# A change to a kernel

A Trainium2 kernel in Tile. Each change is traced through the code before it is run; then its result is given, and at the end why.

## The inputs

From the reference program:

~~~python
D_MODEL = 1024
BATCH = 1
SEQ = 1024
DEPTH = 1
DEC_BATCH = 8
DEC_SEQ = 8
PAST_LEN = 512
PAGE_SIZE = 128
N_BRANCH = 4
MIX_W = D_MODEL // 4
SB_HEADS = 4
SB_HD = MIX_W // SB_HEADS
SB_BLOCK = 128
SB_BIAS_INIT = -7.0
CONV_W = 3
RW_HD = 64
RW_HEADS = MIX_W // RW_HD
RW_DECAY_LORA = 32
RW_A_LORA = 32
RW_G_LORA = 64
RW_COLS = 3 * MIX_W + RW_DECAY_LORA + RW_A_LORA + RW_G_LORA
RW_GN_EPS = 64e-5
CHUNK = 128
SGU_GROUPS = 4
SGU_GD = MIX_W // SGU_GROUPS
N_MEM = 256
X_HEADS = 4
X_HD = D_MODEL // X_HEADS
D_FF = 4 * D_MODEL
ALPHA = (2 * DEPTH) ** 0.25
BETA = (8 * DEPTH) ** -0.25
LN_EPS = 1e-5
OFF_B = 3 * MIX_W
OFF_C = 6 * MIX_W
OFF_D = OFF_C + RW_COLS
IN_COLS = OFF_D + 2 * MIX_W
kernel_name = 'stickbreak_conv_rwkv7_sgu_hybrid_step'
~~~

The reference program's inputs, by name, type and shape:

~~~text
x_prompt: float32 [1, 1024, 1024]
x_sample: float32 [8, 8, 1024]
mem_prompt: float32 [1, 256, 1024]
cache_k: float32 [1, 40, 128, 4, 64]
cache_v: float32 [1, 40, 128, 4, 64]
page_table: int32 [8, 4]
cache_mem_k: float32 [1, 8, 256, 4, 256]
cache_mem_v: float32 [1, 8, 256, 4, 256]
state_conv: float32 [1, 8, 2, 256]
state_wkv: float32 [1, 8, 4, 64, 64]
state_shift: float32 [1, 8, 896]
w_in: float32 [1, 1024, 2944]
sb_bias: float32 [1, 4]
w_gate: float32 [1, 1024, 4096]
b_gate: float32 [1, 4096]
w_branch: float32 [1, 4, 256, 1024]
w_o: float32 [1, 1024, 1024]
conv_w: float32 [1, 3, 256]
rw_mu: float32 [1, 896]
rw_w0: float32 [1, 256]
rw_w2: float32 [1, 32, 256]
rw_a0: float32 [1, 256]
rw_a2: float32 [1, 32, 256]
rw_g2: float32 [1, 64, 256]
rw_kk: float32 [1, 256]
rw_ka: float32 [1, 256]
rw_rk: float32 [1, 4, 64]
rw_gn_g: float32 [1, 256]
rw_gn_b: float32 [1, 256]
sgu_ln_g: float32 [1, 256]
sgu_ln_b: float32 [1, 256]
sgu_ws: float32 [1, 4, 128, 128]
sgu_b: float32 [1, 4, 128]
w_mq: float32 [1, 1024, 1024]
w_mk: float32 [1, 1024, 1024]
w_mv: float32 [1, 1024, 1024]
w_mo: float32 [1, 1024, 1024]
w_up: float32 [1, 1024, 4096]
w_down: float32 [1, 4096, 1024]
ln1_g: float32 [1, 1024]
ln1_b: float32 [1, 1024]
ln2_g: float32 [1, 1024]
ln2_b: float32 [1, 1024]
ln3_g: float32 [1, 1024]
ln3_b: float32 [1, 1024]
~~~

## The kernel

This version passes the check below. Parts that the changes do not touch are left out, as marked.

~~~python
from contextlib import ExitStack
import numpy as np
import concourse.bass as bass
import concourse.tile as tile
from concourse import mybir
F32 = mybir.dt.float32
F32R = mybir.dt.float32r
I32 = mybir.dt.int32
AF = mybir.ActivationFunctionType
ALU = mybir.AluOpType
AX = mybir.AxisListType
PSUM = bass.MemoryType.PSUM
DRAM = bass.MemoryType.DRAM
T = 1088
NP = 1024
CH = ((0, 384), (384, 384), (768, 320))
DEC = float(np.exp(-0.5))
ALPHA = float(2.0 ** 0.25)
C_BG, C_CONV, C_MU, C_W0, C_A0, C_KK, C_KA, C_RK, C_GNG, C_GNB, C_SB = 0, 32, 38, 45, 47, 49, 51, 53, 55, 57, 59
NVEC = 63
CTEMPS = 7
ABUFS = 4
EARLY, LATE = (1, 3), (2, 0)
HR = (slice(0, 64), slice(64, 128))
def sv(a, x):
    return a.rearrange("p (s x) -> p s x", x=x)
class Kern:
    def __init__(self, ctx, tc, I, O, dbg=None):
        self.ctx, self.tc, self.nc, self.I, self.O, self.dbg = ctx, tc, tc.nc, I, O, dbg
        self.wk2 = False
    def pool(self, name, bufs=1, **kw):
        if kw.get("space") is not DRAM:
            kw["reuse_waits"] = "tile"
        return self.tc.tile_pool(name=name, bufs=bufs, **kw)
    def g(self, name, shape=None, pool=None, dtype=F32):
        return (pool or self.gp).tile(shape or [128, 1152], dtype, name=name, tag="g")
    def mm_ps(self, name="mm"):
        self.mmi += 1
        return self.mmp[self.mmi % len(self.mmp)].tile([128, 512], F32, name=name, tag="mm")
    def wk_ps(self, name="wk", tag="wk"):
        return self.psw.tile([128, 512], F32, name=name, tag=tag, bufs=2 if tag == "wk" and self.wk2 else None)
    def act_tables(self, *after):
        ld = self.nc.scalar.preload_act_table_set("natural_log_exp_and_others")
        for a in after:
            self.tc.add_manual_dep(ld.ins, a.ins.name, mybir.DependencyInfo(mybir.DependencyClass.NoSync, mybir.DependencyReason.DATA),
                                   reason="the functions before it are in another set")
    def split_w(self, src, eng=None, pool=None):
# ... lines 48 to 53 left out
        raw = self.wraw.tile([128, 1024], F32, name="wraw", tag="raw")
        nc.sync.dma_start(raw, src)
        hi = ph.tile([128, 1024], F32R, name="whi", tag="hi")
        lo = pl.tile([128, 1024], F32R, name="wlo", tag="lo")
        nc.scalar.copy(hi, raw)
        (eng or self.lo_eng).tensor_sub(lo, raw, hi.bitcast(F32))
        return hi, lo
    def gemm_b(self, ps, n, w, x, kts=8, first=True, last=True):
        nc = self.nc
        steps = []
        for kt in range(kts):
            (wh, wl), (xh, xl) = w(kt), x(kt)
            steps += [(wh, xh), (wh, xl), (wl, xh)]
        for i, (a, b) in enumerate(steps):
            nc.tensor.matmul(ps[:, :n], a, b, start=first and i == 0, stop=last and i == len(steps) - 1)
    def gemm_a(self, ps, n, t, act, w, kts=8):
        nc = self.nc
        steps = []
        for kt in range(kts):
            ah, al = act(kt, t)
            wh, wl = w(kt)
            steps += [(ah, wh), (ah, wl)] if t == 8 else [(ah, wh), (al, wh), (ah, wl)]
        for i, (a, b) in enumerate(steps):
            nc.tensor.matmul(ps[:, :n], a, b, start=i == 0, stop=i == len(steps) - 1)
    @staticmethod
    def chunk_act(hi, lo):
        def f(kt, t):
            c, o = (2, 256) if t == 8 else (t // 3, (t % 3) * 128)
            return hi[c][:, kt, o:o + 128], (None if t == 8 else lo[c][:, kt, o:o + 128])
        return f
    def split_act(self, ps, hi, lo, c, kt, off, n):
        nc = self.nc
        nc.scalar.copy(hi[c][:, kt, off:off + n], ps)
        nc.vector.tensor_sub(lo[c][:, kt, off:off + n], ps, hi[c][:, kt, off:off + n].bitcast(F32))
        e = off + n
        if c == 2 and e == 320:
            nc.vector.tensor_copy(hi[2][:, kt, 320:384], lo[2][:, kt, 256:320].bitcast(F32))
    def run(self):
        tc, nc, I, O = self.tc, self.nc, self.I, self.O
# ... lines 93 to 100 left out
        ident = self.ident = const.tile([128, 128], F32, name="ident")
        vec = self.vec = const.tile([128, NVEC], F32, name="vec")
        eps = self.eps = const.tile([128, 4], F32, name="eps")
# ... lines 104 to 111 left out
        self.hC = self.dr.tile([128, 7, 1097], F32, name="hC")
        self.hD = self.dr.tile([128, 9, 512], F32, name="hD")
        self.qk = self.dr.tile([4, 128, T], F32, name="qk")
        self.vA = self.dr.tile([2, 128, 1152], F32, name="vA")
        self.br = [self.dr.tile([2, 128, T], F32, name=f"br{i}") for i in range(4)]
        self.early = {i: self.dr.tile([8, 128, T], F32, name=f"gate{i}") for i in EARLY}
        self.mkv = self.dr.tile([2, 128, 2048], F32, name="mkv")
        self.bonus = self.dr.tile([128, 2, T], F32, name="bonus")
        self.x1d = self.dr.tile([9, 128, 1024], F32, name="x1d")
# ... lines 121 to 124 left out
        cc = s_c.enter_context(self.pool("cC", side="right"))
        self.psw = s_c.enter_context(self.pool("psc", 1, space=PSUM))
# ... lines 127 to 141 left out
        self.psw = s_a.enter_context(self.pool("psA", 1, space=PSUM))
# ... lines 143 to 164 left out
        self.psw = s_m.enter_context(self.pool("psg", 3, space=PSUM))
# ... lines 166 to 169 left out
        self.psw = ctx.enter_context(self.pool("psw2", 4, space=PSUM))
        self.rest(act, w)
    def load_x(self, c):
        nc, I = self.nc, self.I
        n = CH[c][1]
        for k in range(8):
            rv = self.ct("xraw").rearrange("p r n -> p (r n)")[:, :n]
            nc.sync.dma_start(rv, I[f"x{c}"][:, k, :])
            nc.scalar.copy(self.xhi[c][:, k, :n], rv)
            nc.vector.tensor_sub(self.xlo[c][:, k, :n], rv, self.xhi[c][:, k, :n].bitcast(F32))
        if c == 2:
            nc.vector.tensor_copy(self.xhi[2][:, :, 320:384], self.xlo[2][:, :, 256:320].bitcast(F32))
    def h_tile(self, src, chunks=(0, 1, 2), w=None):
        hi, lo = w or self.split_w(src)
        for c in chunks:
            c0, n = CH[c]
            ps = self.mm_ps()
            self.gemm_b(ps, n, lambda kt: (hi[:, kt * 128:kt * 128 + 128], lo[:, kt * 128:kt * 128 + 128]),
                        lambda kt: (self.xhi[c][:, kt, :n], self.xlo[c][:, kt, :n]))
            yield c, c0, n, ps
    def h_a(self):
        nc, I, O = self.nc, self.I, self.O
# ... lines 192 to 215 left out
        for pr in range(2):
            nc.gpsimd.dma_start(self.vA[pr], st[pr].rearrange("p a b -> p (a b)"))
            nc.gpsimd.dma_start(O["v"][pr], st[pr].rearrange("p a b -> p (a b)"))
    def sb_chunk(self, ps, w, bias, carry, mask):
        nc = self.nc
        z, e = (self.ab.tile([128, 512], F32, name=x, tag=x) for x in ("z", "e"))
# ... lines 222 to 232 left out
        nc.vector.tensor_tensor_scan(rev, rev, rev, carry if carry is not None else 0.0, op0=ALU.add, op1=ALU.max)
# ... lines 234 to 236 left out
    def transpose_sb(self, blocks):
        nc = self.nc
        dst = self.ab.tile([128, 4, 128], F32, name="wT", tag="wT")
        nb, rows = len(blocks), blocks[0].shape[-1]
        ps = self.psw.tile([128, 512], F32, name="wtp", tag="wtp", bufs=1)
        for j, b in enumerate(blocks):
            nc.tensor.transpose(ps[:rows, j * 128:j * 128 + 128], b, self.ident)
        nc.vector.tensor_copy(dst[:rows, :nb, :], ps[:rows, :nb * 128].rearrange("p (j q) -> p j q", q=128))
        return dst
    def branch_a(self, ca):
        nc, I = self.nc, self.I
        am = ca.tile([128, 518], F32, name="am")
        nc.sync.dma_start(am, I["amask"])
        pt = ca.tile([128, 40], I32, name="pt")
        nc.sync.dma_start(pt, I["page_table"])
        ptf = ca.tile([128, 40], F32, name="ptf")
# ... lines 253 to 255 left out
        rows = ca.tile([128, 40], I32, name="rows")
        nc.vector.tensor_copy(rows, ptf)
        own = []
        for pr in range(2):
            qs = ca.tile([128, 64], F32, name="qs", tag="qs", bufs=2)
            nc.sync.dma_start(qs, self.qk[pr][:, NP:T])
            qb = ca.tile([128, 4, 4, 16], F32, name=f"qb{pr}")
# ... lines 263 to 266 left out
            kv = ca.tile([128, 192], F32, name=f"kv{pr}")
            nc.sync.dma_start(kv[:, 0:64], self.qk[2 + pr][:, NP:T])
            nc.sync.dma_start(kv[0:64, 64:192], self.vA[pr][0:64, NP:1152])
            qc = ca.tile([128, 8, 16], F32, name=f"qc{pr}")
# ... lines 271 to 273 left out
        bias = ca.tile([128, 1], F32, name="sbb")
# ... lines 275 to 277 left out
        wP = ca.tile([128, 4, 8, 2, 16], F32, name="wP")
        for pr in range(2):
# ... lines 280 to 282 left out
            kT, v = self.gp.tile([128, NP], F32, name="kT", tag="kT"), self.gp.tile([128, 8, 128], F32, name="v", tag="v")
            nc.sync.dma_start(kT, self.qk[2 + pr][:, 0:NP])
            nc.sync.dma_start(v.rearrange("p a b -> p (a b)"), self.vA[pr][:, 0:NP])
            for i4 in range(2):
                qT = self.gp.tile([128, 512], F32, name="qT", tag="qT")
                nc.sync.dma_start(qT, self.qk[pr][:, i4 * 512:i4 * 512 + 512])
                yo = self.ab.tile([128, 4, 128], F32, name="yo", tag="yo", bufs=1)
                for i in range(4 * i4, 4 * i4 + 4):
# ... lines 291 to 293 left out
                    for o in range(i // 4 * 512, -1, -512):
                        w = min(512, n - o)
                        zps = [self.psw.tile([128, 512], F32, name="z", tag="z", bufs=1) for _ in range(2)]
                        for hh in range(2):
                            nc.tensor.matmul(zps[hh][:, :w], qT[HR[hh], i % 4 * 128:i % 4 * 128 + 128], kT[HR[hh], o:o + w], start=True, stop=True)
                        for hh in range(2):
# ... lines 300 to 302 left out
                            wT = self.ab.tile([128, 4, 128], F32, name="wT", tag="wT")
# ... lines 304 to 309 left out
                yT = self.ab.tile([128, 512], F32, name="wT", tag="wT")
                nc.vector.tensor_copy(yT, self.transpose_sb([yo[:, j, :] for j in range(4)]))
                nc.gpsimd.dma_start(self.br[0][pr, :, i4 * 512:i4 * 512 + 512], yT)
    def transpose_sb(self, blocks):
        ps = self.psw.tile([128, 512], F32, name="wtp", tag="wtp", bufs=1)
        for j, b in enumerate(blocks):
            self.nc.tensor.transpose(ps[:b.shape[-1], j * 128:j * 128 + 128], b, self.ident)
        return ps
    def gather(self, t, src, rows, j):
        self.nc.gpsimd.indirect_dma_start(t, None, src, bass.IndirectOffsetOnAxis(ap=rows[:, j:j + 1], axis=0))
    def sample_a(self, s4, own, bias, am, rows, wP):
        nc, I = self.nc, self.I
        zp = self.psw.tile([128, 512], F32, name="zp", tag="d", bufs=1)
        q32 = lambda pr, s: own[pr][0][:, 2 * s4 + s // 2, 2 * (s % 2):2 * (s % 2) + 2, :].rearrange("p a b -> p (a b)")
        for p in range(2):
            for j in range(4):
                for s in (2 * p, 2 * p + 1):
                    kp = self.ab.tile([128, 256], F32, name="kp", tag="kp", bufs=3)
# ... lines 328 to 333 left out
        for pr in range(2):
            nc.tensor.matmul(zo[64 * pr:64 * pr + 64, 0:64], own[pr][2][:, 64 * s4:64 * s4 + 64], own[pr][1][:, 0:64], start=True, stop=True)
        m0 = 256 + 128 * s4
        wo, S = self.sb_chunk(zo[:, 0:64], 64, bias, None, (0, 64, am[:, m0:m0 + 64], am[:, m0 + 64:m0 + 128]))
# ... lines 338 to 340 left out
        dst = wP.rearrange("p u a s r -> p (u a) s r").rearrange("p (c t) s r -> p c (t s) r", t=2)
        for par in range(2):
            nc.vector.tensor_copy(dst[:, :, 3 * par, :], src[:, :, par, :])
        wTo = self.ab.tile([64, 128], F32, name="wTo", tag="yos", bufs=2)
        nc.vector.tensor_copy(wTo, self.transpose_sb([wo[:, 0:64]])[0:64, 0:128])
        y = self.psw.tile([128, 512], F32, name="ysp", tag="d", bufs=1)
        for pr in range(2):
            nc.tensor.matmul(y[64 * pr:64 * pr + 64, 0:128], wTo[:, 64 * pr:64 * pr + 64], own[pr][1][0:64, 64:192], start=True, stop=False)
        for s in range(4):
            vp = self.ab.tile([128, 4, 256], F32, name="vp", tag="vp", bufs=1)
# ... lines 351 to 356 left out
        ys = self.ab.tile([128, 128], F32, name="ys", tag="yos", bufs=2)
        nc.vector.tensor_copy(ys, y[:, 0:128])
        ps = self.transpose_sb([ys])
        yo = self.ab.tile([128, 64], F32, name="yos", tag="yos", bufs=2)
        for hh in range(2):
            nc.vector.tensor_copy(sv(yo[HR[hh]], 8), ps[HR[hh], 0:128].rearrange("p (s h q) -> p s h q", h=2, q=8)[:, :, hh, :])
        nc.gpsimd.dma_start(self.br[0][:, :, NP + 32 * s4:NP + 32 * s4 + 32].rearrange("r p n -> p r n"), yo.rearrange("p (r n) -> p r n", r=2))
    def branch_b(self):
        nc, I, O, db = self.nc, self.I, self.O, self.db
        for pr in range(2):
# ... lines 367 to 370 left out
            stc = self.sm.tile([128, 16], F32, name="stc", tag="stc")
# ... lines 372 to 382 left out
            cv = self.sm.tile([128, 9, 2], F32, name="cv", tag="cv")
# ... lines 384 to 398 left out
    def h_d(self):
        nc, I = self.nc, self.I
        for half in range(2):
            w = [self.split_w(I["w_d"][half * 2 + j]) for j in range(2)]
            wd = lambda kt: tuple(a[:, (kt % 4) * 256:(kt % 4) * 256 + 256] for a in w[kt // 4])
            for t0 in (0, 4, 8):
# ... lines 405 to 415 left out
                P = 128 if t0 < 8 else 64
                nc.gpsimd.dma_start(self.hD[:P, t0:t0 + nt, half * 256:half * 256 + 256], st[:P, :nt])
    def branch_d(self, dp):
        nc, I, O = self.nc, self.I, self.O
        gb = dp.tile([128, 2, 256], F32, name="sgln")
        nc.sync.dma_start(gb.rearrange("p a b -> p (a b)"), I["sgu_ln"])
        sb = dp.tile([128, 8], F32, name="sgub")
        nc.sync.dma_start(sb, I["sgu_b"])
        ws = dp.tile([128, 4, 128], F32, name="ws")
        nc.sync.dma_start(ws.rearrange("p a b -> p (a b)"), I["sgu_ws"])
        w8 = dp.tile([64, 4, 64], F32, name="ws8")
        nc.sync.dma_start(w8.rearrange("p a b -> p (a b)"), I["sgu_ws8"])
        tm = dp.tile([128, 192], F32, name="tmask")
# ... lines 429 to 431 left out
        for t0, nt in ((0, 4), (4, 4), (8, 1)):
            P, w, b0 = (128, ws, 0) if t0 < 8 else (64, w8, 4)
            u, v = (dp.tile([128, 4, 256], F32, name=x, tag=x) for x in ("du", "dv"))
# ... lines 435 to 443 left out
            for g in range(4):
                e = slice(64 * g, 64 * g + 64)
                ps = self.psw.tile([128, 512], F32, name="dg", tag="d", bufs=1)
# ... lines 447 to 449 left out
            for pr in range(2):
                ps = self.psw.tile([128, 512], F32, name="dtr", tag="d", bufs=1)
# ... lines 452 to 454 left out
                yT = dp.tile([128, 512], F32, name="yTD", tag="yTD")
                nc.scalar.copy(yT[:, :n], ps[:, :n])
                nc.gpsimd.dma_start(self.br[3][pr, :, t0 * 128:t0 * 128 + n], yT[:, :n])
    def layer_norm(self, d, P, n, g, b):
        nc = self.nc
        ng = (n + 511) // 512
        st = self.sm.tile([128, 2, 6], F32, name="bn", tag="bn")
        for i in range(ng):
            nc.vector.bn_stats(st[:P, i, :], d[:, i * 512:min(n, i * 512 + 512)])
        mv = self.sm.tile([128, 2], F32, name="mv", tag="bnmv")
        nc.vector.bn_aggr(mv[:P], st[:P, :ng, :])
        rs = self.sm.tile([128, 3], F32, name="rs", tag="bnrs")
# ... lines 467 to 472 left out
    def ct(self, name, tag="t"):
        return self.tp.tile([128, 2, 264], F32, name=name, tag=tag, bufs=CTEMPS if tag == "t" else 4)
    def cf(self, name, n, tag="t"):
        return self.ct(name, tag).rearrange("p r n -> p (r n)")[:, :2 * n].rearrange("p (r n) -> p r n", n=n)
    def h_c(self, cc):
        nc, I, O = self.nc, self.I, self.O
        sh0 = cc.tile([128, 56], F32, name="sh0")
        shn = cc.tile([128, 7, 9], F32, name="shn")
        nc.sync.dma_start(sh0, I["shift0"])
        st, w = {}, {}
        def head(m):
            st[m] = t = self.g("stC", pool=self.db)
            nc.vector.memset(t[:, 0:1], 0.0)
            nc.vector.tensor_copy(sv(t[:, 1025:1097], 9)[:, :, 0:1], sh0[:, 8 * m:8 * m + 8].rearrange("p (s x) -> p s x", x=1))
        def part(m, chunks):
            smp = sv(st[m][:, 1025:1097], 9)
            for c, c0, n, ps in self.h_tile(None, chunks, w[m]):
                k = min(n, NP - c0)
                nc.scalar.copy(st[m][:, 1 + c0:1 + c0 + k], ps[:, :k])
                if k < n:
                    nc.scalar.copy(smp[:, :, 1:9], sv(ps[:, k:n], 8))
        def tail(m):
            nc.vector.tensor_copy(shn[:, m, 0:1], st[m][:, 1024:1025])
            nc.vector.tensor_copy(shn[:, m, 1:9].rearrange("p (s x) -> p s x", x=1), sv(st[m][:, 1025:1097], 9)[:, :, 8:9])
            nc.gpsimd.dma_start(self.hC[:, m], st[m][:, :1097])
# ... lines 498 to 513 left out
    def branch_c(self, cc):
        nc, I, O = self.nc, self.I, self.O
        vec = self.vec
        self.cc = cc
        cm = self.cm = cc.tile([128, 648], F32, name="cmask")
        self.lw = cc.tile([128, 256], F32, name="lw")
        self.smask = cc.tile([128, 320], F32, name="smask")
        self.omu = cc.tile([128, 7], F32, name="omu")
# ... lines 522 to 525 left out
        self.S = [cc.tile([128, 2, 2, 64], F32, name=f"S{i}") for i in range(2)]
# ... lines 527 to 529 left out
        TT = self.TT = cc.tile([128, 8, 128], F32, name="TT")
# ... lines 531 to 548 left out
        for hh in range(2):
            nc.gpsimd.dma_start(O["p_wkv"][HR[hh]], self.S[0][HR[hh], :, hh, :])
    def c_pre(self, c):
        nc, vec, cc = self.nc, self.vec, self.cc
        smp = c == 4
        n, x, o, w = (64, 8, 1025, 72) if smp else (256, 64, 256 * c, 257)
        ns = n // x
        V = lambda q, pr: vec[:, q + pr:q + pr + 1]
# ... lines 557 to 559 left out
        def shifted(m, k, name, tag="t"):
            raw, xs = self.ct("raw"), self.cf(name, n, tag)
            nc.sync.dma_start(raw[:, :k, :w], self.hC[:, m:m + k, o:o + w])
            for i in range(k):
                mu, om = vec[:, C_MU + m + i:C_MU + m + i + 1], self.omu[:, m + i:m + i + 1]
                if smp:
                    cur, prev, out = sv(raw[:, i, 0:72], 9)[:, :, 1:9], sv(raw[:, i, 0:72], 9)[:, :, 0:8], sv(xs[:, i], 8)
                else:
                    cur, prev, out = raw[:, i, 1:n + 1], raw[:, i, 0:n], xs[:, i]
                nc.scalar.mul(out, prev, mu)
                nc.vector.scalar_tensor_tensor(out, cur, om, out, op0=ALU.mult, op1=ALU.add)
            return xs
        def headsum(a):
            ps = self.wk_ps("hs")
            nc.tensor.matmul(ps[:, :2 * n].rearrange("p (r n) -> p r n", n=n), self.bones, a, start=True, stop=True)
            return ps[:, :2 * n].rearrange("p (r n) -> p r n", n=n)
        xl = shifted(6, 1, "xl")[:, 0]
        tl = d["tl"] = cc.tile([128, 256], F32, name="tl", tag="tl", bufs=3)
# ... lines 578 to 581 left out
        for rows, dst, b in ((slice(0, 32), sg, C_W0), (slice(32, 64), a, C_A0)):
# ... lines 583 to 589 left out
        for pr in range(2):
            nc.vector.tensor_tensor_scan(sg[:, pr], self.smask[:, 256:320] if smp else self.smask[:, 0:256], sg[:, pr], 0.0, op0=ALU.mult, op1=ALU.add)
        Pp = flat(self.ct("Pp"))[:, :2 * ns * (x + 1)].rearrange("p (s x) -> p s x", x=x + 1)
        pc = d["pc"] = cc.tile([128, 2, 8], F32, name="pc", tag="pc", bufs=2)
# ... lines 594 to 598 left out
        else:
# ... lines 600 to 605 left out
            nc.gpsimd.tensor_copy(pc[:, :, 4:5], m4[:, :, 0:1])
        nc.scalar.activation(pc[:, :, 0:8 if smp else 5], pc[:, :, 0:8 if smp else 5], AF.Exp, scale=-DEC)
        nc.scalar.activation(sx, Pp[:, :, 1:x + 1], AF.Exp, scale=DEC)
        nc.scalar.activation(Pp, Pp, AF.Exp, scale=-DEC)
        Pi = sg
        kk, rn = self.cf("kkv", n), self.cf("rn", n)
        for pr in range(2):
            nc.scalar.mul(kk[:, pr], k[:, pr], V(C_KK, pr))
        nc.scalar.activation(rn, kk, AF.Square)
        ps = headsum(rn)
        nc.vector.tensor_scalar(rn, ps, 1e-24, None, op0=ALU.max)
        self.rsqrt(rn, self.cf("rs", n), kk, nc.gpsimd)
        at, bh, kh, v = (self.cf(q, n, "v") for q in ("at", "bh", "kh", "v"))
        rt = flat(cc.tile([128, 2, 256], F32, name="rt", tag="rt", bufs=2))[:, :2 * n].rearrange("p (r n) -> p r n", n=n)
        nc.vector.scalar_tensor_tensor(by(at), by(kk), -1.0, Pp[:, :, 0:x], op0=ALU.mult, op1=ALU.mult)
        nc.gpsimd.tensor_mul(bh, kk, a)
        nc.vector.tensor_mul(bh, bh, Pi)
        for pr in range(2):
            nc.vector.tensor_scalar(a[:, pr], a[:, pr], 1.0, V(C_KA, pr), op0=ALU.subtract, op1=ALU.mult)
        nc.vector.scalar_tensor_tensor(k, a, 1.0, k, op0=ALU.add, op1=ALU.mult)
        nc.gpsimd.tensor_mul(kh, k, Pi)
        r = shifted(0, 2, "xr")
        nc.vector.tensor_mul(by(rt), by(r), Pp[:, :, 1:x + 1])
        for pr in range(2):
            nc.vector.scalar_tensor_tensor(r[:, pr], r[:, pr], V(C_RK, pr), k[:, pr], op0=ALU.mult, op1=ALU.mult)
        raw = self.ct("raw")
        nc.sync.dma_start(raw[:, :, :w], self.hC[:, 4:6, o:o + w])
        for i in range(2):
            mu, om = vec[:, C_MU + 4 + i:C_MU + 5 + i], self.omu[:, 4 + i:5 + i]
            if smp:
                cur, prev, out = sv(raw[:, i, 0:72], 9)[:, :, 1:9], sv(raw[:, i, 0:72], 9)[:, :, 0:8], sv(v[:, i], 8)
            else:
# ... lines 638 to 641 left out
        nc.vector.tensor_mul(r, ps, v)
        c0 = NP if smp else 256 * c
        nc.gpsimd.dma_start(self.bonus[:, :, c0:c0 + n], r)
        d.update(at=at, bh=bh, kh=kh, v=v, rt=rt)
        return d
    def rsqrt(self, s, r, out, eng=None):
        nc = self.nc
        eng = eng or nc.vector
        nc.scalar.activation(r, s, AF.Ln)
        nc.scalar.activation(r, r, AF.Exp, scale=-0.5)
        nc.vector.tensor_mul(s, s, r)
        eng.tensor_mul(out, out, r)
        nc.vector.tensor_mul(s, s, r)
        nc.vector.tensor_scalar(s, s, -0.5, 1.5, op0=ALU.mult, op1=ALU.add)
        nc.vector.tensor_mul(out, out, s)
    def c_blocks(self, d):
        nc, cm, cc = self.nc, self.cm, self.cc
        smp = d["c"] == 4
        nblk, nb = (1, 64) if smp else (2, 128)
        at, bh, kh, rt, v = (d[q] for q in ("at", "bh", "kh", "rt", "v"))
        tok = d["tok"] = cc.tile([128, 4, 3, 128], F32, name="tok", tag="tok", bufs=2)
        Mrb = d["Mrb"] = cc.tile([128, 4, 2, 128], F32, name="Mrb", tag="Mrb", bufs=2)
        X = d["X"] = cc.tile([128, 4, 2, 2, 64], F32, name="X", tag="X", bufs=2)
        Y = d["Y"] = cc.tile([128, 2, 256], F32, name="Y", tag="Y", bufs=2)
        L = d["L"] = cc.tile([128, 4, 2, 128], F32, name="L", tag="L", bufs=2)
        if smp:
            nc.gpsimd.memset(L, 0.0)
        lt, le = (cm[:64, 512:576], cm[:64, 576:640]) if smp else (cm[:, 128:256], cm[:, 256:384])
        lte = cm[:64, 512:640].rearrange("p (m t) -> p m t", t=64) if smp else cm[:, 128:384].rearrange("p (m t) -> p m t", t=128)
        for pr in range(2):
            for b in range(nblk):
                pb, cs = 2 * pr + b, slice(128 * b, 128 * b + nb)
                ps = self.wk_ps("tk")
                for i, s in enumerate((at, bh, kh, v)):
                    nc.tensor.transpose(ps[:nb, i * 128:i * 128 + 128], s[:, pr, cs], self.ident)
                nc.scalar.copy(tok[:nb, pb].rearrange("p k f -> p (k f)"), ps[:nb, 128:512])
                nc.scalar.copy(X[:nb, pb, :, 1, :], ps[:nb, 0:128].rearrange("p (h i) -> p h i", h=2))
                g = self.psw.tile([128, 2, 4, 128], F32, name="gr", tag="gr")
                for j, (p, q) in enumerate(((bh, at), (kh, at), (kh, rt), (bh, rt))):
                    for hh in range(2):
                        nc.tensor.matmul(g[:nb, hh, j, :nb], p[HR[hh], pr, cs], q[HR[hh], pr, cs], start=True, stop=True)
                m2 = lambda m: m[:, None, :].to_broadcast([nb, 2, nb])
                lm = cc.tile([128, 2, 2, 128], F32, name="lm", tag="lm", bufs=2)
                nc.vector.tensor_mul(L[:nb, pb, :, :nb], g[:nb, :, 0, :nb], m2(lt))
                nc.vector.tensor_mul(lm[:nb, :, :, :nb], g[:nb, :, 1:3, :nb], lte[:, None].to_broadcast([nb, 2, 2, nb]))
                nc.vector.tensor_mul(Mrb[:nb, pb, :, :nb], g[:nb, :, 3, :nb], m2(le))
                xy = self.wk_ps("xy")
                vtok = tok[:nb, pb, 2]
                for hh in range(2):
                    nc.tensor.matmul(xy[:nb, HR[hh]], lm[:nb, hh, 0, :nb], vtok[:, HR[hh]], start=True, stop=True)
                for hh in range(2):
                    nc.tensor.matmul(xy[HR[hh], 128:128 + nb], vtok[:, HR[hh]], lm[:nb, hh, 1, :nb], start=True, stop=True)
                nc.scalar.copy(X[:nb, pb, :, 0, :], xy[:nb, 0:128].rearrange("p (h i) -> p h i", h=2))
                nc.scalar.copy(Y[:, pr, cs], xy[:, 128:128 + nb])
    def c_solve(self, d):
        nc, cc, c = self.nc, self.cc, d["c"]
        L = d["L"]
        Ld = self.dr.tile([4, 8, 32, 32], F32, name="Ld", tag=f"Ld{c}")
        Li = cc.tile([128, 32, 32], F32, name="Li", tag="Li")
        Ti = cc.tile([128, 8, 32], F32, name="Ti", tag="Ti")
        tp = cc.tile([128, 8, 32], F32, name="tpr", tag="tpr")
        for q in range(4):
            nc.sync.dma_start(Ld[q].rearrange("i s t -> s i t"), L[32 * q:32 * q + 32, :, :, 32 * q:32 * q + 32].rearrange("s b h t -> s (b h) t"))
        for e in range(4):
            nc.sync.dma_start(Li[32 * e:32 * e + 32], Ld.rearrange("q i s t -> (q i) s t"))
        if c < 4:
            Lf = L.rearrange("p b h t -> p (b h) t")
            nc.gpsimd.tensor_mul(Lf, Lf, self.cm[:, None, 384:512].to_broadcast([128, 8, 128]))
# ... lines 710 to 712 left out
        for t in range(1, 32):
            h = t // 4 + 1
            tv = tf[:, :h * (t + 1)].rearrange("p (a s) -> p a s", s=t + 1)
            nc.vector.tensor_mul(tv, Ti[:, 0:h, 0:t + 1], Li[:, 0:t + 1, t:t + 1].rearrange("p s o -> p o s").to_broadcast([128, h, t + 1]))
            nc.vector.tensor_reduce(Ti[:, 0:h, t:t + 1], tv, axis=AX.X, op=ALU.add)
        Td = self.dr.tile([4, 8, 8, 4, 32], F32, name="Td", tag=f"Td{c}")
        for e in range(4):
            nc.sync.dma_start(Td[:, :, :, e, :].rearrange("q i l t -> (q i) l t"), Ti[32 * e:32 * e + 32])
        TT = self.TT
        for q in range(4):
            nc.sync.dma_start(TT[32 * q:32 * q + 32, :, 32 * q:32 * q + 32], Td[q].rearrange("i l e t -> (l e) i t"))
    def c_uw(self, d):
        nc, cc = self.nc, self.cc
        smp = d["c"] == 4
        nblk, nb = (1, 64) if smp else (2, 128)
        TT, X, L = self.TT, d["X"], d["L"]
        WT = d["WT"] = cc.tile([128, 2, 256], F32, name="WT", tag="WT")
        work = [(pr, b, 2 * pr + b) for pr in range(2) for b in range(nblk)]
        if not smp:
            for pr, b, pb in work:
                p1 = self.wk_ps("u1")
                for hh in range(2):
                    nc.tensor.matmul(p1[:, hh * 128:hh * 128 + 128], TT[:, 2 * pb + hh, :], X[:, pb, hh].rearrange("p k f -> p (k f)"), start=True, stop=True)
                e1 = cc.tile([128, 2, 128], F32, name="e1", tag="e1")
                nc.scalar.copy(e1.rearrange("p h f -> p (h f)"), p1[:, 0:256])
                p2 = self.wk_ps("u2")
                for hh in range(2):
                    nc.tensor.matmul(p2[:, hh * 128:hh * 128 + 128], L[:, pb, hh, :], e1[:, hh, :], start=True, stop=True)
                xv = X[:, pb].rearrange("p h k f -> p (h k f)")
                nc.vector.tensor_add(xv, xv, p2[:, 0:256])
        for pr, b, pb in work:
            cs = slice(128 * b, 128 * b + nb)
            ps = self.wk_ps("uw")
            for hh in range(2):
                nc.tensor.matmul(ps[:nb, HR[hh]], TT[:nb, 2 * pb + hh, :nb], X[:nb, pb, hh, 0, :], start=True, stop=True)
            for hh in range(2):
                nc.tensor.matmul(ps[HR[hh], 128:128 + nb], X[:nb, pb, hh, 1, :], TT[:nb, 2 * pb + hh, :nb], start=True, stop=True)
            nc.scalar.copy(X[:nb, pb, :, 0, :], ps[:nb, 0:128].rearrange("p (h i) -> p h i", h=2))
            nc.scalar.copy(WT[:, pr, cs], ps[:, 128:128 + nb])
    def c_chain(self, d):
        nc, cc = self.nc, self.cc
        cols = lambda pr: slice(64 * pr, 64 * pr + 64)
        wide = lambda pr: slice(128 * pr, 128 * pr + 128)
        tok, Mrb, WT, rt, Y, pc = (d[q] for q in ("tok", "Mrb", "WT", "rt", "Y", "pc"))
        U = d["X"].rearrange("p (r b) h k i -> p b r h k i", b=2)
        flat = lambda a: a.rearrange("p h i -> p (h i)")
        S, S2 = self.S
        for hh in range(2):
            nc.vector.tensor_mul(S2[HR[hh], :, hh, :], S[HR[hh], :, hh, :], pc[HR[hh], :, 4:5].to_broadcast([64, 2, 64]))
        S, S2 = S2, S
        for kx in range(4):
            b, q, ts = kx // 2, HR[kx % 2], slice(64 * kx, 64 * kx + 64)
            SA = cc.tile([128, 2, 2, 64], F32, name="SA", tag="SA", bufs=2)
            st = self.psa.tile([128, 2, 512], F32, name="st", tag="st")
            yps, sn = st[:, 0, 256:384], st[:, 1, 0:256]
            for pr in range(2):
                nc.tensor.matmul(st[q, 0, wide(pr)], WT[:, pr, ts], flat(S[:, pr]), start=True, stop=True)
            nc.vector.tensor_add(SA[q], st[q, 0, 0:256].rearrange("p (r h i) -> p r h i", r=2, h=2), U[q, b, :, :, 0, :])
            tmp = cc.tile([128, 2, 64], F32, name="tmpS", tag="tmpS")
            for hh in range(2):
                nc.gpsimd.tensor_mul(tmp[HR[hh]], S[HR[hh], :, hh, :], pc[HR[hh], :, kx:kx + 1].to_broadcast([64, 2, 64]))
            for pr in range(2):
                nc.tensor.matmul(sn[:, wide(pr)], tok[q, 2 * pr + b, 1], tok[q, 2 * pr + b, 2], start=pr == 0, stop=False)
            for pr in range(2):
                nc.tensor.matmul(yps[:, cols(pr)], flat(S[:, pr]), rt[:, pr, ts], start=pr == 0, stop=False)
            for pr in range(2):
                nc.tensor.matmul(sn[:, wide(pr)], tok[q, 2 * pr + b, 0], flat(SA[q, pr]), start=False, stop=pr == 1)
            for pr in range(2):
                for hh in range(2):
                    nc.vector.scalar_tensor_tensor(S2[HR[hh], pr, hh, :], sn[HR[hh], 128 * pr + 64 * hh:128 * pr + 64 * hh + 64], pc[HR[hh], pr, kx:kx + 1],
                                                   tmp[HR[hh], pr, :], op0=ALU.mult, op1=ALU.add)
            for pr in range(2):
                for hh in range(2):
                    nc.tensor.matmul(yps[HR[hh], cols(pr)], SA[q, pr, hh, :], Mrb[q, 2 * pr + b, hh, q], start=False, stop=pr == 1)
            nc.vector.tensor_add(Y[:, :, ts], Y[:, :, ts], yps.rearrange("p (r t) -> p r t", t=64))
            S, S2 = S2, S
        self.S = [S, S2]
    def c_sample(self, d):
        nc, I, O, cm, cc = self.nc, self.I, self.O, self.cm, self.cc
        tok, Mrb, X, WT, rt, Y, pc = (d[q] for q in ("tok", "Mrb", "X", "WT", "rt", "Y", "pc"))
        for pr in range(2):
            S0, wx = self.ct("S0").rearrange("p r n -> p (r n)")[:, 0:512].rearrange("p (s i) -> p s i", i=64), \
# ... lines 795 to 800 left out
            st = self.psa.tile([128, 2, 512], F32, name="sas", tag="st")
            snp = self.psw.tile([128, 2, 4, 128], F32, name="snp", tag="gr")[:, 0].rearrange("p a b -> p (a b)")
            SA = cc.tile([128, 128], F32, name="SAs", tag="SA", bufs=2)
            for hh in range(2):
                R = HR[hh]
                for s in range(8):
                    nc.tensor.matmul(st[0:64, hh, 0:64], wx[R, 64 * s:64 * s + 64], S0[R, s, :], start=s == 0, stop=s == 7)
                    nc.tensor.matmul(yps[R, 8 * s:8 * s + 8], S0[R, s, :], rt[R, pr, 8 * s:8 * s + 8], start=s == 0, stop=s == 7)
                nc.vector.tensor_add(SA[0:64, R], st[0:64, hh, 0:64], X[0:64, 2 * pr, hh, 0, :])
                nc.tensor.matmul(ym[R, 0:64], SA[0:64, R], Mrb[0:64, 2 * pr, hh, 0:64], start=True, stop=True)
                for i, (src, lh) in enumerate(((SA[0:64, R], tok[0:64, 2 * pr, 0, R]), (tok[0:64, 2 * pr, 2, R], tok[0:64, 2 * pr, 1, R]))):
                    ex = self.ct("ex").rearrange("p r n -> p (r n)")[0:64, 0:512]
                    nc.vector.tensor_mul(ex.rearrange("p (s e) -> p s e", e=64), src[:, None, :].to_broadcast([64, 8, 64]),
                                         cm[0:64, 640:648, None].to_broadcast([64, 8, 64]))
                    nc.tensor.matmul(snp[R], lh, ex, start=i == 0, stop=i == 1)
            nc.vector.tensor_add(S0, S0, snp.rearrange("p (s i) -> p s i", i=64))
            nc.vector.tensor_mul(S0, S0, pc[:, pr, :, None].to_broadcast([128, 8, 64]))
            nc.gpsimd.dma_start(O["s_wkv"][pr], S0.rearrange("p s i -> p (s i)"))
            for p in (yps, ym):
                nc.vector.tensor_add(Y[:, pr, 0:64], Y[:, pr, 0:64], p[:, 0:64])
    def c_norm(self, d):
        nc, vec, cc, n = self.nc, self.vec, self.cc, d["n"]
        V = lambda q, pr: vec[:, q + pr:q + pr + 1]
        c0 = NP if d["c"] == 4 else 256 * d["c"]
        Y = d["Y"][:, :, :n]
        q, q2 = (cc.tile([128, 2, 2, 128], F32, name=x, tag="lm", bufs=2).rearrange("p a b c -> p (a b c)")[:, :2 * n]
                 .rearrange("p (r n) -> p r n", n=n) for x in ("gnq", "gnr"))
        bo = cc.tile([128, 2, 256], F32, name="bor", tag="bor")[:, :, :n]
        nc.sync.dma_start(bo, self.bonus[:, :, c0:c0 + n])
        ps = self.wk_ps("gn")
        pv = ps[:, :2 * n].rearrange("p (r n) -> p r n", n=n)
        nc.tensor.matmul(pv, self.bones, Y, start=True, stop=True)
        nc.vector.scalar_tensor_tensor(Y, pv, -1.0 / 64, Y, op0=ALU.mult, op1=ALU.add)
        nc.scalar.activation(q, Y, AF.Square)
        ps = self.wk_ps("gn")
        pv = ps[:, :2 * n].rearrange("p (r n) -> p r n", n=n)
        nc.tensor.matmul(pv, self.bones, q, start=True, stop=True)
        nc.vector.tensor_scalar(q, pv, 1.0 / 64, 64e-5, op0=ALU.mult, op1=ALU.add)
        self.rsqrt(q, q2, Y)
        for pr in range(2):
            nc.scalar.activation(Y[:, pr], Y[:, pr], AF.Identity, scale=V(C_GNG, pr), bias=V(C_GNB, pr))
        nc.gpsimd.tensor_add(Y, Y, bo)
        ps = self.wk_ps("gt")
        for pr in range(2):
            nc.tensor.matmul(ps[:, pr * n:pr * n + n], self.lw[64:128, 128 * pr:128 * pr + 128], d["tl"][64:128, :n], start=True, stop=True)
        nc.vector.tensor_mul(Y, Y, ps[:, :2 * n].rearrange("p (r n) -> p r n", n=n))
        nc.gpsimd.dma_start(self.br[2][:, :, c0:c0 + n].rearrange("r p n -> p r n"), Y)
    def mem_kv(self, mp):
        nc, I, O = self.nc, self.I, self.O
        mh, ml = [], []
        for j in range(2):
            raw = self.wraw.tile([128, 1024], F32, name="mraw", tag="raw")
            nc.sync.dma_start(raw, I["memT"][j])
            h = mp.tile([128, 4, 256], F32R, name=f"memh{j}")
            l = mp.tile([128, 4, 256], F32R, name=f"meml{j}")
# ... lines 856 to 861 left out
        for m in range(16):
# ... lines 863 to 865 left out
            st = mp.tile([128, 256], F32, name="mst", tag="mst", bufs=2)
# ... lines 867 to 870 left out
            else:
# ... lines 872 to 875 left out
                st = mp.tile([128, 256], F32, name="mst", tag="mst", bufs=2)
# ... lines 877 to 882 left out
    def load_br(self, pool, i):
        nc = self.nc
        bh = [self.g("bhi", pool=pool, dtype=F32R) for _ in range(2)]
        bl = [self.g("blo", pool=pool, dtype=F32R) for _ in range(2)]
        for c, (c0, n) in enumerate(CH):
            raw = self.wraw.tile([128, 1024], F32, name="braw", tag="raw")
            rv = raw[:, :2 * n].rearrange("p (k n) -> p k n", n=n)
            nc.sync.dma_start(rv, self.br[i][:, :, c0:c0 + n].rearrange("k p n -> p k n"))
            for k in range(2):
                nc.scalar.copy(bh[k][:, c0:c0 + n], rv[:, k, :])
                nc.vector.tensor_sub(bl[k][:, c0:c0 + n], rv[:, k, :], bh[k][:, c0:c0 + n].bitcast(F32))
        return bh, bl
    def gate_w(self, i, m):
        nc, I = self.nc, self.I
        w = self.split_w(I["w_gate"][8 * i + m])
        raw = self.wraw.tile([128, 1024], F32, name="pwr", tag="raw")[:, :256]
        nc.sync.dma_start(raw, I["w_br"][i, m])
        ph = self.pw.tile([128, 256], F32R, name="pwh", tag="pwh", bufs=2)
        pl = self.pw.tile([128, 256], F32R, name="pwl", tag="pwl", bufs=2)
        nc.scalar.copy(ph, raw)
        nc.vector.tensor_sub(pl, raw, ph.bitcast(F32))
        return w, (ph, pl)
    def gate_tile(self, i, m, br, pp_ps, sgp, early=False, w=None):
        nc, I = self.nc, self.I
        bh, bl = br
        (hi, lo), (ph, pl) = w or self.gate_w(i, m)
        for c, (c0, n) in enumerate(CH):
# ... lines 910 to 916 left out
            sg = sgp.tile([128, 384], F32, name="sg", tag="sg", bufs=2 if early else 3)
            b = 8 * i + m
            if early:
                r, d = sg[:, :n], sgp.tile([128, 384], F32, name="sd", tag="sd", bufs=2)[:, :n]
# ... lines 921 to 932 left out
    def gate_early(self, pool, i):
        w = self.gate_w(i, 0)
        br = self.load_br(pool, i)
        for m in range(8):
            for c, (cs, p) in enumerate(self.gate_tile(i, m, br, lambda: self.mm_ps("pp"), pool, True, None if m else w)):
                self.nc.sync.dma_start(self.early[i][m, :, cs], p)
                yield c
    def gates(self, w3):
        nc, I, mp = self.nc, self.I, self.mp
# ... lines 942 to 944 left out
        def add(i, m):
            if i == LATE[0]:
                mix.append(self.g("mix", pool=self.xp))
                nc.sync.dma_start(mix[m][:, :T], self.early[EARLY[0]][m])
                ad = self.sp.tile([128, T], F32, name="add", tag="add", bufs=2)
                nc.sync.dma_start(ad, self.early[EARLY[1]][m])
                nc.gpsimd.tensor_add(mix[m][:, :T], mix[m][:, :T], ad)
            for cs, p in self.gate_tile(i, m, br, lambda: self.wk_ps("pp"), self.sp, w=None if i != LATE[0] or m else w):
                nc.gpsimd.tensor_add(mix[m][:, cs], mix[m][:, cs], p)
                yield
# ... lines 955 to 974 left out
    def new_act(self):
        hi = [self.ap.tile([128, 8, 384], F32R, name=f"ah{c}") for c in range(3)]
        lo = [self.ap.tile([128, 8, 384 if c < 2 else 320], F32R, name=f"al{c}") for c in range(3)]
        return hi, lo
    def split_mix(self, mix, act, c):
        nc = self.nc
        hi, lo = act
        c0, n = CH[c]
        for m in range(8):
            src = mix[m][:, c0:c0 + n]
            nc.scalar.copy(hi[c][:, m, :n], src)
            nc.vector.tensor_sub(lo[c][:, m, :n], src, hi[c][:, m, :n].bitcast(F32))
            if c == 2:
                nc.vector.tensor_copy(hi[2][:, m, 320:384], lo[2][:, m, 256:320].bitcast(F32))
    def out_proj(self, act, wsrc, xsrc, lnw, spill=None, w0=None):
# ... lines 990 to 994 left out
        for half in range(2):
# ... lines 996 to 998 left out
            for t in range(9):
                P = 128 if t < 8 else 64
# ... lines 1001 to 1007 left out
                if t == 8:
                    ex = self.exp.tile([64, 512], F32, name="ex8", tag="ex8", bufs=1)
# ... lines 1010 to 1021 left out
    def norm_rows(self, d, P, g, b):
        nc = self.nc
        st = self.sm.tile([128, 2, 6], F32, name="bn", tag="bn")
        for i in range(2):
            nc.vector.bn_stats(st[:P, i, :], d[:, i * 512:i * 512 + 512])
        mv = self.sm.tile([128, 2], F32, name="mv", tag="bnmv")
        nc.vector.bn_aggr(mv[:P], st[:P])
        rs = self.sm.tile([128, 2], F32, name="rs", tag="bnrs")
# ... lines 1030 to 1037 left out
    def to_act(self, act, y, t):
        nc = self.nc
        hi, lo = act
        P = 128 if t < 8 else 64
# ... lines 1042 to 1053 left out
    def softmax(self, ps, name="pT"):
        nc, sm = self.nc, self.pm
        v = ps.rearrange("p (h k) -> p h k", k=256)
        mx = sm.tile([128, 2], F32, name="mx", tag="mx", bufs=2)
        nc.vector.tensor_reduce(mx, v, axis=AX.X, op=ALU.max)
        nc.vector.tensor_scalar(mx, mx, -0.0625, None, op0=ALU.mult)
        p = sm.tile([128, 2, 256], F32, name="p", tag="p", bufs=2)
        su = sm.tile([128, 2], F32, name="su", tag="su", bufs=2)
# ... lines 1062 to 1070 left out
        pT = sm.tile([128, 4, 128], F32, name=name, tag=name, bufs=2 if name == "pT" else 1)
        nc.scalar.copy(pT.rearrange("p a b -> p (a b)"), tp)
        return pT
    def sample_x(self, qs, split):
        nc, I, pm = self.nc, self.I, self.pm
        sel = pm.tile([64, 32], F32, name="sel")
        nc.sync.dma_start(sel, I["sel"])
        z = pm.tile([128, 512], F32, name="zs")
        def own(src, name):
            t = self.gp.tile([128, 4, 4, 64], F32R, name=name, tag="g")
            nc.vector.memset(t.rearrange("p a s x -> p (a s x)").bitcast(F32), 0.0)
            t4 = t.rearrange("p (a b) s x -> p a b s x", b=2)
            for s4 in range(4):
                v, c = src(s4), 8 * s4
                nc.scalar.copy(t4[:, :, :, s4, c:c + 8], v)
                nc.vector.tensor_sub(t4[:, :, :, s4, 32 + c:40 + c], v, t4[:, :, :, s4, c:c + 8].bitcast(F32))
            return t
        parts = [(s2, hp) for s2 in range(2) for hp in range(2)]
        for s2, hp in parts:
# ... lines 1090 to 1099 left out
            r, lo = slice(64 * s2 + 32 * hp, 64 * s2 + 32 * hp + 32), pm.tile([128, 512], F32, name="slo", tag="p", bufs=2)
# ... lines 1101 to 1103 left out
        for s2, hp in parts:
# ... lines 1105 to 1114 left out
            o = pm.tile([128, 512], F32, name="so", tag="p", bufs=2)
# ... lines 1116 to 1120 left out
    def rest(self, act, w):
        nc, I, O, ctx = self.nc, self.I, self.O, self.ctx
# ... lines 1123 to 1129 left out
        mk, mv = pm.tile([128, 8, 256], F32, name="mk"), pm.tile([128, 2, 1024], F32, name="mv")
# ... lines 1131 to 1134 left out
        at = self.new_act()
        qs = pm.tile([128, 8, 64], F32, name="qs")
# ... lines 1137 to 1146 left out
        def split(ps, n, c, o, ks):
            nc.scalar.copy(at[0][c][:, ks, o:o + n], ps)
            nc.vector.tensor_sub(at[1][c][:, ks, o:o + n], ps, at[0][c][:, ks, o:o + n].bitcast(F32))
# ... lines 1150 to 1177 left out
        def up(m, pool):
            h_, l_ = self.g("fh", pool=fp, dtype=F32R), self.g("fl", pool=pool, dtype=F32R)
            hi, lo = self.split_w(I["w_up"][m])
            for c, (c0, n) in enumerate(CH):
# ... lines 1182 to 1184 left out
                r = rp.tile([128, 384], F32, name="r", tag="r")
# ... lines 1186 to 1191 left out
        def down(ms, hl, last=None):
            w = [self.split_w(I["w_down"][m]) for m in ms]
            act = lambda kt, t: tuple(a[:, t * 128:t * 128 + 128] for a in hl[kt])
            for t in (range(9) if not last else (8, *range(8))):
                P = 128 if t < 8 else 64
                for half in range(2):
# ... lines 1198 to 1204 left out
                    if t == 8:
                        ex = self.exp.tile([64, 512], F32, name="ex8", tag="ex8", bufs=1)
# ... lines 1207 to 1215 left out
        gb = [self.ap.tile([128, 1024], F32, name=x, tag="ah0" if i else "al0") for i, x in enumerate(("lng", "lnb"))]
# ... lines 1217 to 1219 left out
def _ktiles(w, m):
    M = w.shape[1]
    return w.reshape(8, 128, M // m, m).transpose(2, 1, 0, 3)
def _consts():
# ... lines 1224 to 1228 left out
    cm = np.zeros((128, 648), f)
# ... lines 1230 to 1253 left out
    return {"sel": np.tile(np.eye(32, dtype=f), (2, 1)), "cmask": cm, "amask": am, "tmask": tm, "smask": np.tile(sm, (128, 1)), "teye": te.reshape(128, 8, 32), "ident": np.eye(128, dtype=f)}
def _prep(a):
# ... lines 1256 to 1280 left out
    d["page_table"] = np.concatenate([np.tile(pt.reshape(1, 32), (128, 1)), np.repeat(pt.T, 32, 0)], 1)
# ... lines 1282 to 1285 left out
    rep = lambda v: np.tile(v.reshape(1, -1), (128, 1))
# ... lines 1287 to 1300 left out
    sb[:64, 4:8] = np.tile(b[:8], (8, 1))
# ... lines 1302 to 1307 left out
_OUTS = {"y": (T, 1024), "kT": (2, 128, T), "v": (2, 128, 1152), "mkT": (128, 8, 256), "mv": (128, 2, 1024), "conv": (2, 128, 18),
# ... lines 1309 to 1327 left out
def _build(tc, ins, outs):
    with ExitStack() as ctx:
        Kern(ctx, tc, ins, outs).run()
def kernel(**inputs):
    import concourse.bacc as bacc
    from concourse.bass_utils import run_bass_kernel_spmd
    arrays = _prep({k: np.asarray(v) for k, v in inputs.items()})
    nc = bacc.Bacc("TRN2", target_bir_lowering=False, num_devices=1)
    ins = {k: nc.dram_tensor(f"in_{k}", v.shape, mybir.dt.from_np(v.dtype), kind="ExternalInput").ap() for k, v in arrays.items()}
    outs = {k: nc.dram_tensor(f"out_{k}", s, F32, kind="ExternalOutput").ap() for k, s in _OUTS.items()}
    with tile.TileContext(nc) as tc:
        _build(tc, ins, outs)
    r = run_bass_kernel_spmd(nc, [{f"in_{k}": v for k, v in arrays.items()}], core_ids=[0])
    return _post({k: r.results[0][f"out_{k}"] for k in _OUTS})
~~~

## The check

Each version is built for the chip and then run in the instruction-level simulator with its race detector on. The run must end, and the outputs must be finite and agree with the reference within bounds. A version can fail by a data race, a semaphore race, a deadlock, NaN or inf, wrong values, a read of memory that it has not written, or a refusal by the build. The simulator fills memory that was never written with NaN and refuses most reads of bytes that still belong to an earlier tile. Tile gives a tile its slot at its first write; tiles of one tag take their slots in the order in which the code first writes them, while other ready work may be reordered; a deadlock over slots is found when the kernel is built.

## Change 1, to the kernel above

~~~diff
--- before.py
+++ after.py
@@ -660,13 +660,12 @@
         nblk, nb = (1, 64) if smp else (2, 128)
         at, bh, kh, rt, v = (d[q] for q in ("at", "bh", "kh", "rt", "v"))
         tok = d["tok"] = cc.tile([128, 4, 3, 128], F32, name="tok", tag="tok", bufs=2)
-        Mrb = d["Mrb"] = cc.tile([128, 4, 2, 128], F32, name="Mrb", tag="Mrb", bufs=2)
         X = d["X"] = cc.tile([128, 4, 2, 2, 64], F32, name="X", tag="X", bufs=2)
         Y = d["Y"] = cc.tile([128, 2, 256], F32, name="Y", tag="Y", bufs=2)
-        L = d["L"] = cc.tile([128, 4, 2, 128], F32, name="L", tag="L", bufs=2)
+        LM = cc.tile([128, 4, 2, 2, 128], F32, name="LM", tag="LM", bufs=2)
+        L, Mrb = d["L"], d["Mrb"] = LM[:, :, :, 0, :], LM[:, :, :, 1, :]
         if smp:
             nc.gpsimd.memset(L, 0.0)
-        lt, le = (cm[:64, 512:576], cm[:64, 576:640]) if smp else (cm[:, 128:256], cm[:, 256:384])
         lte = cm[:64, 512:640].rearrange("p (m t) -> p m t", t=64) if smp else cm[:, 128:384].rearrange("p (m t) -> p m t", t=128)
         for pr in range(2):
             for b in range(nblk):
@@ -676,15 +675,13 @@
                     nc.tensor.transpose(ps[:nb, i * 128:i * 128 + 128], s[:, pr, cs], self.ident)
                 nc.scalar.copy(tok[:nb, pb].rearrange("p k f -> p (k f)"), ps[:nb, 128:512])
                 nc.scalar.copy(X[:nb, pb, :, 1, :], ps[:nb, 0:128].rearrange("p (h i) -> p h i", h=2))
-                g = self.psw.tile([128, 2, 4, 128], F32, name="gr", tag="gr")
-                for j, (p, q) in enumerate(((bh, at), (kh, at), (kh, rt), (bh, rt))):
+                lm = cc.tile([128, 2, 2, 128], F32, name="lm", tag="lm", bufs=2)
+                for p, dst in ((bh, LM[:nb, pb, :, :, :nb]), (kh, lm[:nb, :, :, :nb])):
+                    g = self.psw.tile([128, 2, 2, 128], F32, name="gr", tag="gr", bufs=2)
                     for hh in range(2):
-                        nc.tensor.matmul(g[:nb, hh, j, :nb], p[HR[hh], pr, cs], q[HR[hh], pr, cs], start=True, stop=True)
-                m2 = lambda m: m[:, None, :].to_broadcast([nb, 2, nb])
-                lm = cc.tile([128, 2, 2, 128], F32, name="lm", tag="lm", bufs=2)
-                nc.vector.tensor_mul(L[:nb, pb, :, :nb], g[:nb, :, 0, :nb], m2(lt))
-                nc.vector.tensor_mul(lm[:nb, :, :, :nb], g[:nb, :, 1:3, :nb], lte[:, None].to_broadcast([nb, 2, 2, nb]))
-                nc.vector.tensor_mul(Mrb[:nb, pb, :, :nb], g[:nb, :, 3, :nb], m2(le))
+                        for j, q in enumerate((at, rt)):
+                            nc.tensor.matmul(g[:nb, hh, j, :nb], p[HR[hh], pr, cs], q[HR[hh], pr, cs], start=True, stop=True)
+                    nc.vector.tensor_mul(dst, g[:nb, :, :, :nb], lte[:, None].to_broadcast([nb, 2, 2, nb]))
                 xy = self.wk_ps("xy")
                 vtok = tok[:nb, pb, 2]
                 for hh in range(2):
@@ -701,12 +698,11 @@
         Ti = cc.tile([128, 8, 32], F32, name="Ti", tag="Ti")
         tp = cc.tile([128, 8, 32], F32, name="tpr", tag="tpr")
         for q in range(4):
-            nc.sync.dma_start(Ld[q].rearrange("i s t -> s i t"), L[32 * q:32 * q + 32, :, :, 32 * q:32 * q + 32].rearrange("s b h t -> s (b h) t"))
+            nc.sync.dma_start(Ld[q].rearrange("(b h) s t -> s b h t", h=2), L[32 * q:32 * q + 32, :, :, 32 * q:32 * q + 32])
         for e in range(4):
             nc.sync.dma_start(Li[32 * e:32 * e + 32], Ld.rearrange("q i s t -> (q i) s t"))
         if c < 4:
-            Lf = L.rearrange("p b h t -> p (b h) t")
-            nc.gpsimd.tensor_mul(Lf, Lf, self.cm[:, None, 384:512].to_broadcast([128, 8, 128]))
+            nc.gpsimd.tensor_mul(L, L, self.cm[:, None, None, 384:512].to_broadcast([128, 4, 2, 128]))
         nc.sync.dma_start(Ti, self.I["teye"])
         nc.vector.memset(Li.rearrange("p a b -> p (a b)")[:, 0::33], 1.0)
         tf = tp.rearrange("p a s -> p (a s)")
@@ -799,7 +795,7 @@
             nc.vector.tensor_copy(wx[:, 504:512], WT[:, pr, 56:64])
             yps, ym = self.wk_ps("yss"), self.wk_ps("ym")
             st = self.psa.tile([128, 2, 512], F32, name="sas", tag="st")
-            snp = self.psw.tile([128, 2, 4, 128], F32, name="snp", tag="gr")[:, 0].rearrange("p a b -> p (a b)")
+            snp = self.psw.tile([128, 512], F32, name="snp", tag="gr", bufs=2)
             SA = cc.tile([128, 128], F32, name="SAs", tag="SA", bufs=2)
             for hh in range(2):
                 R = HR[hh]
@@ -823,8 +819,7 @@
         V = lambda q, pr: vec[:, q + pr:q + pr + 1]
         c0 = NP if d["c"] == 4 else 256 * d["c"]
         Y = d["Y"][:, :, :n]
-        q, q2 = (cc.tile([128, 2, 2, 128], F32, name=x, tag="lm", bufs=2).rearrange("p a b c -> p (a b c)")[:, :2 * n]
-                 .rearrange("p (r n) -> p r n", n=n) for x in ("gnq", "gnr"))
+        q, q2 = self.cf("gnq", n), self.cf("gnr", n)
         bo = cc.tile([128, 2, 256], F32, name="bor", tag="bor")[:, :, :n]
         nc.sync.dma_start(bo, self.bonus[:, :, c0:c0 + n])
         ps = self.wk_ps("gn")
~~~

### Trace

1. The hunks in order.
- Hunk 1 (c_blocks head): tiles `Mrb` and `L` (each [128,4,2,128], bufs=2) merge into `LM` [128,4,2,2,128], tag "LM", bufs=2. `L` is plane 0 and `Mrb` plane 1. `lt` and `le` are removed.
- Hunk 2 (c_blocks loop): PSUM tile `g` goes from [128,2,4,128] (one slot) to [128,2,2,128] (tag "gr", bufs=2), one tile per p in (bh, kh). Three `tensor_mul` become two, both masked by `lte`.
- Hunk 3 (c_solve): the `Ld` DMA moves its rearrange to the DRAM side, and the GpSimd mask multiply works on the 4-D view `L`.
- Hunk 4 (c_sample): `snp` becomes [128,512], tag "gr", bufs=2.
- Hunk 5 (c_norm): `q, q2` move from tag "lm" in `cc` to `self.cf`, tag "t" of pool `tp` (CTEMPS = 7 slots).

2. Space. In SBUF, `L` and `Mrb` held 4·2·128·4 = 4096 B each, twice over, 16 KiB together. `LM` is 8192 B × 2 = 16 KiB, the same total. In PSUM, old `g` held 2·4·128·4 = 4096 B, two banks in one slot. New `g` holds 2·2·128·4 = 2048 B, one bank, with two slots. `snp` at 512 fp32 is also one bank. Tag "gr" still costs two banks, so neither memory grows.

3. Masks and values. Do the planes receive the same products as before?
- The old code wrote `L = g[0]·lt` with (bh, at) and `Mrb = g[3]·le` with (bh, rt).
- It wrote `lm = g[1:3]·lte` with (kh, at), (kh, rt).
- `lte` covers `cm[:, 128:384]` as m=0 → 128:256 (`lt`) and m=1 → 256:384 (`le`). For smp these are 512:576 and 576:640.
- For p=bh, j=0 is (bh, at) under `lt` into `LM[..., 0, :]` = `L`, and j=1 is (bh, rt) under `le` into plane 1 = `Mrb`.
- For p=kh, `lm` receives the same pair as before.

`dst` is [nb,2,2,nb] and matches the broadcast. One input is in PSUM and one in SBUF, which VectorE allows. The arithmetic matches the old code.

4. Bank layout of the new `g`. The written line is

`nc.tensor.matmul(g[:nb, hh, j, :nb], p[HR[hh], pr, cs], q[HR[hh], pr, cs], start=True, stop=True)`

In the old tile, `g[:, hh, j]` began at byte hh·2048 + j·512. So hh=0 filled the first bank (bytes 0 to 2047) and hh=1 the second (2048 to 4095). In the new tile the offset is hh·1024 + j·512:
- (hh=0, j=0): bytes 0–511
- (hh=0, j=1): bytes 512–1023
- (hh=1, j=0): bytes 1024–1535
- (hh=1, j=1): bytes 1536–2047

All four outputs lie in one bank, on partitions 0 to nb−1.

5. Row tiles of those matmuls. `HR = (slice(0, 64), slice(64, 128))`. For hh=0 both operands start at SBUF partition 0 with K=64, and for hh=1 both start at partition 64. The Trainium skill, "TensorE: Matmul & The Clock Gate", says the row position of a tile comes from the operands' start partition, and that matmuls in distinct row groups run concurrently, starting a few nanoseconds apart. They start and end in program order, but that does not keep their write windows apart. So hh=0 is row tile 0 and hh=1 is row tile 64.

6. Does anything separate the two row tiles? First trip, c=0, pr=0, b=0, p=bh, nb=128. TensorE issues (0, at), (0, rt), (1, at), (1, rt) back to back.
- The second writes bytes 512–1023 from row tile 0, in all four quadrants.
- The third writes bytes 1024–1535 from row tile 64, in the same bank and quadrants.
- The byte ranges are disjoint.
- Inputs `bh`, `at` and `rt` were complete after c_pre, so no input wait falls between them.
- The only reader, `tensor_mul(dst, g[...])`, comes after all four.

The Trainium skill, "PSUM — Partial Sum Buffer", states that different row tiles may not access one bank at the same time and that software must synchronize them. It also reports that two such writes into one bank × quadrant raise the collision error at four or more columns. Each matmul here writes 128 columns. Tile gives two TensorE instructions only queue order, which does not suffice across row tiles. The third matmul therefore collides with the second.

7. Other trips. The same pattern repeats for p=kh in the second slot, for pb = 1, 2, 3, and for every chunk c. In the sample chunk (nb=64, pb = 0, 2) the outputs cover quadrants 0 and 1, with 64 columns at the same offsets, again in one bank from both row tiles. The neighbouring `xy` matmuls read operands from partitions 0 to nb−1 for both hh, so they share a row tile and do not have this problem.

8. Written bits. Each `start=True` clears the bits of the whole bank but not the data. No matmul into `g` accumulates, so the earlier three outputs stay readable. This adds no fault.

9. The `L` view.
- The smp memset covers plane 0 only, which is what c_solve's DMA reads for q up to 3.
- c_sample reads `Mrb[0:64, 2 * pr, hh, 0:64]`, written at pb = 0, 2.
- c_chain reads `Mrb[q, 2 * pr + b, hh, q]`, fully written when nb=128.

Every read has a writer.

10. Hunk 3. The DRAM side becomes s b h t with i = (b h), the same mapping as before. On the SBUF side, b steps 512 elements, h steps 256, and t is a run of 32 inside the partition. Partitions come from dim 0 only. The GpSimd operand has three free dims and stays in SBUF, and the broadcast [128,4,2,128] fits. It touches plane 0 only, so `Mrb` keeps its values.

11. Hunk 4. `snp[R]` takes two accumulating matmuls per hh, with operands `lh` and `ex` on partitions 0–63. The outputs go to different column tiles, that is different quadrants. Both come from the same row tile, and the shape is unchanged.

12. Hunk 5. `cf` gives 528 fp32 per partition, of which 2n = 512 are used. `q` is first written by the Square and `q2` by the Ln in `rsqrt`, each before its read. Can seven "t" slots run out when c_norm interleaves with a later c_pre? The calling order in branch_c (lines 531 to 548) is left out, so this cannot be settled.

13. Weighing. Values, space and first writes hold on the printed lines. The slot question of step 12 is possible but undecided. The fault of steps 4 to 7 occurs on every schedule, from the first c_blocks trip: two row tiles write one PSUM bank in the same quadrants with nothing between them but queue order. The forecast is a PSUM bank conflict reported as a data race. A refusal at build time for the same cause is the lesser alternative.

Verdict before the run: it fails with a data race (chance of passing: 10 in 100).

### Result

The version failed with a data race.

~~~text
PsumBankConflict: PSUM bank conflict (core 0): PE WRITE(gr_973) and the earlier PE WRITE(gr_973) both use PSUM bank 4, partitions 0-31, and nothing orders them: the earlier instruction is PE instruction #654 and engine PE is only synchronized with PE instructions through #605. PSUM collision: two Tensor Engine matmuls from different row tiles (stationary operands at SBUF partitions 0 and 64, tiling mode 64x128) write the same PSUM bank quadrant (partitions 0-127 and 0-127) without ordering. The PE array runs different row tiles of one tiling mode concurrently; on trn2 this is NRT error 1004 (PSUM_COLLISION) at 4 or more fp32 columns per matmul and silently wrong sums at 1-2 columns.
Prior Instruction I-975 :  PE Matmult wait:S[DVE_49]>=83 out=[dt.float32@gr_973_set+128:[[512, 128], [1, 128]]] in=[dt.float32@rt_933_set:[[512, 64], [1, 128]], dt.float32@bh_930_set:[[528, 64], [1, 128]]] start_tensor_calc=True stop_tensor_calc=True tile_size=(64, 128) tile_position=(0, 0) 
Current Instruction I-976 :  PE Matmult out=[dt.float32@gr_973_set+256:[[512, 128], [1, 128]]] in=[dt.float32@at_929_set+33792:[[528, 64], [1, 128]], dt.float32@bh_930_set+33792:[[528, 64], [1, 128]]] start_tensor_calc=True stop_tensor_calc=True tile_size=(64, 128) tile_position=(64, 0) 
~~~

## Trying a fix

Steps 4 to 6 found it. I-975 writes `gr_973` at +128 from tile_position (0, 0), the hh=0, j=1 product. I-976 writes at +256 from (64, 0), hh=1, j=0, also in bank 4. The repair needs one bank per `hh`; a two-bank `g` also keeps both fused multiplies.

~~~diff
--- before.py
+++ after.py
@@ -677,10 +677,10 @@
                 nc.scalar.copy(X[:nb, pb, :, 1, :], ps[:nb, 0:128].rearrange("p (h i) -> p h i", h=2))
                 lm = cc.tile([128, 2, 2, 128], F32, name="lm", tag="lm", bufs=2)
-                for p, dst in ((bh, LM[:nb, pb, :, :, :nb]), (kh, lm[:nb, :, :, :nb])):
-                    g = self.psw.tile([128, 2, 2, 128], F32, name="gr", tag="gr", bufs=2)
+                g = self.psw.tile([128, 2, 4, 128], F32, name="gr", tag="gr")
+                for j, (p, q) in enumerate(((bh, at), (bh, rt), (kh, at), (kh, rt))):
                     for hh in range(2):
-                        for j, q in enumerate((at, rt)):
-                            nc.tensor.matmul(g[:nb, hh, j, :nb], p[HR[hh], pr, cs], q[HR[hh], pr, cs], start=True, stop=True)
-                    nc.vector.tensor_mul(dst, g[:nb, :, :, :nb], lte[:, None].to_broadcast([nb, 2, 2, nb]))
+                        nc.tensor.matmul(g[:nb, hh, j, :nb], p[HR[hh], pr, cs], q[HR[hh], pr, cs], start=True, stop=True)
+                for j, dst in ((0, LM[:nb, pb, :, :, :nb]), (2, lm[:nb, :, :, :nb])):
+                    nc.vector.tensor_mul(dst, g[:nb, :, j:j + 2, :nb], lte[:, None].to_broadcast([nb, 2, 2, nb]))
                 xy = self.wk_ps("xy")
                 vtok = tok[:nb, pb, 2]
@@ -796,5 +796,5 @@
             yps, ym = self.wk_ps("yss"), self.wk_ps("ym")
             st = self.psa.tile([128, 2, 512], F32, name="sas", tag="st")
-            snp = self.psw.tile([128, 512], F32, name="snp", tag="gr", bufs=2)
+            snp = self.psw.tile([128, 1024], F32, name="snp", tag="gr")[:, :512]
             SA = cc.tile([128, 128], F32, name="SAs", tag="SA", bufs=2)
             for hh in range(2):
~~~

The `hh` stride is 2048 bytes again, so row tiles 0 and 64 write different banks. Tag `gr` costs one two-bank slot, the same total as two one-bank slots; `snp` takes that size too. The finer double buffering is given up, while `LM` and the two multiplies stay. The single slot makes both tiles wait for their readers, as in the passing kernel. Later faults in the moved `gnq` and `gnr` or the 4-D DMA could still show, but seem unlikely. Chance of passing: 88 in 100.

The patched version passed the check.

The pass confirms that one bank per `hh` cures the fault, and the bank total holds. It was not run on a chip. "The repair needs one bank per `hh`" is too strong: a wait between the two row tiles' matmuls would also serve. The patch gives up the second `gr` slot, also for `snp`, and with it the possible overlap of successive tiles. No run tested the moved `gnq` and `gnr` or the 4-D DMA alone.

## Why change 1 failed

The rule is in the message and in the Trainium skill, "PSUM — Partial Sum Buffer": matmuls from different row tiles of one tiling mode must not write one bank × quadrant unordered. Before the change `g` was `[128, 2, 4, 128]`, so hh stepped 512 elements and each row tile had its own bank.

The fault is a real one for the chip too, not only for the check: message and skill page both give error 1004 at 4 or more columns, and these matmuls write 128 (not run on a chip).

The trace in hindsight. Steps 4 to 6 decided it, and steps 4 and 5 hold.

Step 6 overstates "back to back": the second matmul, I-975, carries `wait:S[DVE_49]>=83`. The third, I-976, carries none, so "no input wait falls between them" holds for the colliding pair and the finding stands.

Step 12 left the "t" slot question open on unprinted branch_c lines. The build found no deadlock, and the patched version leaves that hunk alone and passes, so the doubt is closed. The lesser alternative of step 13, a refusal at build, did not occur: the message comes from the run.

To carry over. When a change shrinks or reorders the dims of a PSUM tile, compute the bank of each matmul output and the start partition of its operands. Outputs from different row tiles of one tiling mode (here partitions 0 and 64) that share a quadrant need separate banks, or a wait or an explicit drain between them.
